# A change to a kernel

A Trainium2 kernel in raw Bass. Each change is traced through the code before it is run; then its result is given, and at the end why.

## The inputs

From the reference program:

~~~python
D_MODEL = 1024
BATCH = 1
SEQ = 256
DEPTH = 2
SSM_HEAD_DIM = 64
SSM_HEADS = D_MODEL // SSM_HEAD_DIM
SSM_WIDTH = SSM_HEADS * SSM_HEAD_DIM
SSM_GROUPS = 2
SSM_STATE = 128
SSM_CONV = 7
SSM_CHUNK = 128
ATTN_HEAD_DIM = 64
ATTN_HEADS = D_MODEL // ATTN_HEAD_DIM
ATTN_KV_HEADS = ATTN_HEADS // 4
ATTN_WIDTH = ATTN_HEADS * ATTN_HEAD_DIM
KV_WIDTH = ATTN_KV_HEADS * ATTN_HEAD_DIM
WINDOW = 128
ATTN_BLOCK = 128
KEY_SPAN = ATTN_BLOCK + 2 * WINDOW
REL_BUCKETS = 32
REL_MAX_DIST = 128
MIX_WIDTH = SSM_WIDTH + ATTN_WIDTH
D_FF = 256 * ((8 * D_MODEL // 3 + 255) // 256)
FFN_CONV = 3
NORM_EPS = 1e-6
BC_WIDTH = SSM_GROUPS * SSM_STATE
CONV_CH = SSM_WIDTH + 2 * BC_WIDTH
Z_END = SSM_WIDTH
XBC_END = Z_END + CONV_CH
DT_END = XBC_END + 2 * SSM_HEADS
Q_END = DT_END + ATTN_WIDTH
K_END = Q_END + KV_WIDTH
IN_COLS = K_END + KV_WIDTH
DEPTH_2 = 4
N_MIXERS = 4
N_CONV_LAYERS = (DEPTH_2 + 3) // 4
N_HGRN_LAYERS = (DEPTH_2 + 2) // 4
N_MLSTM_LAYERS = (DEPTH_2 + 1) // 4
def setup_inputs(seed=0):
    out = dict(first_inputs(seed))
    for name, value in second_inputs(seed + 1).items():
        if name != "x":
            out[name + "_2"] = value
    return out
def setup_inputs(seed=0):
    import zlib
    import numpy as np
    out = dict(_drawn_inputs(seed))
    spreads = {}
    factors = {'conv_b': 3.465,
     'attn_sink': 8.0,
     'ffn_conv_b': 7.838,
     'ffn_conv_b_2': 6.284,
     'cc_b_pw1_2': 8.0,
     'cc_dw_b_2': 7.736,
     'cc_ln_g_2': 5.485,
     'cc_ln_b_2': 8.0,
     'cc_b_pw2_2': 3.581,
     'hg_lb_logits_2': 8.0,
     'hg_norm_g_2': 8.0,
     'ml_conv_b_2': 8.0,
     'ml_w_gates_2': 6.057,
     'ml_norm_g_2': 7.621,
     'ml_skip_2': 8.0}
    for name, (base, spread) in spreads.items():
        noise = np.random.default_rng([zlib.crc32(name.encode()), seed]).standard_normal(out[name].shape)
        drawn = base * np.exp(spread * noise) if base else spread * noise
        out[name] = jnp.asarray(drawn.astype(out[name].dtype))
    for name, factor in factors.items():
        out[name] = (out[name] * factor).astype(out[name].dtype)
    return out
~~~

## The kernel

This version passes the check below. Parts that the changes do not touch are left out, as marked.

~~~python
import itertools
from contextlib import ExitStack
import numpy as np
import concourse.bass as bass
from concourse import mybir
F32 = mybir.dt.float32
I32 = mybir.dt.int32
ALU = mybir.AluOpType
ACT = mybir.ActivationFunctionType
AX = mybir.AxisListType.X
P = 128
T = 256
NT = T // P
D = 1024
KD = D // P
# ... lines 16 to 27 left out
DFF = 2816
FT = DFF // P
L1, L2 = 2, 4
# ... lines 31 to 50 left out
RING = 5
# ... lines 52 to 54 left out
ADA_COLS = 6 * D // P
ADA_UNITS = 6 * D // UC
FAST_FROM = 2
FAST_GATES = False
FORM_SLOTS = 4
# ... lines 60 to 90 left out
class Signals:
    def __init__(self, sem):
# ... lines 93 to 108 left out
        self.unit_used = sem("unit_used")
# ... lines 110 to 223 left out
        self.form_first = sem("form_first")
        self.form_third = sem("form_third")
        self.form_last = sem("form_last")
        self.tform_ready = sem("tform_ready")
        self.mid_ready = sem("mid_ready")
        self.mid_read = sem("mid_read")
        self.corner_read = sem("corner_read")
def weight_plan(a):
    phases, units, jobs = {}, [0], [0]
    def job(phase, sources):
        made = []
        for src, kt in sources:
# ... lines 236 to 252 left out
    for l in range(L1):
# ... lines 254 to 271 left out
        made = [[] for _ in parts]
# ... lines 273 to 324 left out
def build(nc, a, out):
    with ExitStack() as ctx:
        def sb(name, shape, dt=F32):
            return ctx.enter_context(nc.sbuf_tensor("sb_" + name, [P] + shape, dt))
        def sem(name):
            return ctx.enter_context(nc.semaphore(name))
# ... lines 331 to 368 left out
        ada = sb("ada", [L2, ADA_COLS])
        lb = sb("lb", [2, KD])
        lnp = sb("lnp", [2, 4, KD])
        bmean = sb("bmean", [2 * L2])
# ... lines 373 to 377 left out
        small = sb("small", [256])
# ... lines 379 to 393 left out
        L = [ctx.enter_context(nc.psum_tensor(f"job_bank{i}", [P, 512], F32)) for i in range(4)]
        M = [ctx.enter_context(nc.psum_tensor(f"mix_bank{i}", [P, 512], F32)) for i in range(4)]
        s = Signals(sem)
        unit_in = [sem(f"unit_in{i}") for i in range(RING)]
        ada_in = [sem(f"ada_in{i}") for i in range(ADA_RING)]
        bank_read = [sem(f"bank_read{i}") for i in range(4)]
# ... lines 400 to 419 left out
        first_w = small[:, 128:128 + KD]
# ... lines 421 to 423 left out
        ms_tok = small[:, 80:80 + NT]
        rs_tok = small[:, 84:84 + NT]
# ... lines 426 to 435 left out
        mx = small[:, 0:48].rearrange("p (v b e j) -> p v b e j", b=2, e=2, j=NT)
        ffn = Place(keep.at)
        fact = ffn(FT, T)
# ... lines 439 to 444 left out
        wforms = arena[:, 0:FORM_SLOTS * FORMS * half_k * P]\
            .rearrange("p (s f k c) -> p s f k c", f=FORMS, k=half_k, c=P)
        assert FORM_SLOTS * FORMS * half_k * P <= keep.at
        hform = t2[:, :, :].rearrange("p k t -> p (k t)").rearrange("p (f k c) -> p f k c", f=4, c=P)
        wide = ada_w.rearrange("p u k c -> p (u k c)")
        fform = [wide[:, 4 * P * 4 * i:4 * P * (4 * i + kt // 2)].rearrange("p (f k c) -> p f k c", f=4, c=P)
                 for i, kt in enumerate((8, 8, 6))]
# ... lines 452 to 458 stand in the diff
        assert cc.at <= keep.at
        cc = Place(keep.at)
        cc_gate = cc(KD, T)
        cc_u = cc(KD, CC_U)
        cc_v = cc(KD, T)
        cc_u4 = cc(CC_PE_TILES, 4, CC_U4)
        hg = Place(0)
# ... lines 466 to 472 left out
        hms = small[:, 96:112]
# ... lines 474 to 476 left out
        lbe = hg(L2, KD)
        lbs = small[:, 160:160 + 4 * KD].rearrange("p (l k) -> p l k", k=KD)
# ... lines 479 to 492 left out
        ml_ct = small[:, 64:64 + NT * ML_HEADS].rearrange("p (j h) -> p j h", h=ML_HEADS)
        sbk = Place(0)
        sb_q, sb_k, sb_v, sb_o = sbk(KD, T), sbk(KD, T), sbk(NT, D), sbk(KD, T)
        sb_z, sb_ee, sb_sp = ([sbk(2, 3, P) for _ in range(2)] for _ in range(3))
        sb_a = [sbk(2, 3, P) for _ in range(PAIRS)]
        fin_g, fin_b = fin_rows[:, 0:D], fin_rows[:, D:2 * D]
        fin_v = small[:, 128:160].rearrange("p (v j) -> p v j", j=NT)
        def fin_bank(k, j):
            b = [L[job[0] % 4] for job in glu_jobs(2, L2 - 1)[2]]
# ... lines 502 to 506 left out
        PC = {n: PAR0[n] for n, _ in PAR_ROWS}
        def pcol(name, at):
            return par[:, PC[name] + at:PC[name] + at + 1]
        def slot(unit):
            return ring[:, unit % RING, :, :]
        landed, got, units = {}, [0] * RING, []
        for _, made in jobs:
            for unit, src, kt in made:
                units.append((unit, src, kt))
        for unit, src, kt in sorted(units, key=lambda u: u[0]):
            got[unit % RING] += 16 * len(pieces(slot(unit), src))
            landed[unit] = got[unit % RING]
        def pair(bank):
            return bank[:, :].rearrange("p (t n) -> p t n", t=2)
        def quad(bank):
            return bank[:, :].rearrange("p (t n) -> p t n", t=4)
        def done_units(job):
            return job[1][-1][0] + 1
        def read_out(eng, job):
            eng.wait_ge(bank_read[job[0] % 4], job[0] // 4 + 1)
        def glu_jobs(stack, l):
            up = plan[((f"glu{stack}", l), "up")]
            return up[0::2], up[1::2], plan[((f"glu{stack}", l), "down")]
# ... lines 530 to 536 stand in the diff
        def form_slot(unit):
            return wforms[:, form_no[unit] % FORM_SLOTS, :, :, :]
        def form_free(eng, unit):
            if form_no[unit] >= FORM_SLOTS:
                eng.wait_ge(s.unit_used, fast_units[form_no[unit] - FORM_SLOTS][0] + 1)
        def tform_no(l, u=None):
            return 3 * (4 * (l - FAST_FROM) + (0 if u is None else u + 1))
        def corners(unit, kt):
            w, n = slot(unit), kt // 2
            return w[:, 0:n, 0:P], w[:, n:kt, 0:P], w[:, 0:n, P:UC], w[:, n:kt, P:UC]
        def products(eng, stack, l, i):
            if stack == 1:
                read_out(eng, glu_jobs(1, l)[1][i])
            else:
                eng.wait_ge(s.act_ready, FT // 2 * l + i + 1)
# ... lines 552 to 571 left out
        def _(sp):
# ... lines 573 to 588 left out
            held = plan["pw1"][-1][1][-1][0] + RING
            for unit, src, kt in sorted(units, key=lambda u: u[0]):
                if unit == held:
# ... lines 592 to 600 left out
                if unit >= RING:
                    sp.wait_ge(s.unit_used, unit - RING + 1)
                for dst, part in pieces(slot(unit)[:, 0:kt, 0:width(src)], src):
                    sp.dma_start(dst, part).then_inc(unit_in[unit % RING], 16)
# ... lines 605 to 611 left out
        def _(pool):
            count = [0]
            def step(ins):
                count[0] += 1
                ins.then_inc(s.pool_step, 1)
                pool.wait_ge(s.pool_step, count[0])
# ... lines 618 to 719 left out
                    src = bass.AP(dw_dram.tensor, r * KD, [[row, 32], [32 * row, 4], [1, CC_W4]])
                    pool.dma_start(cc_w4[32 * r:32 * r + 32, :, :], src).then_inc(s.dw4_in, 16)
            def tap_weights():
                pool.wait_ge(s.dw4_in, 64)
                for n in range(CC_PE_TILES):
                    m = CC_DVE_TILES + n
                    taps = cc_w4[:, :, m:m + 4 * (CC_ROUNDS - 1) * KD + 1:4 * KD].rearrange("p g j -> p j g")
# ... lines 727 to 738 stand in the diff
                    ssd_rows(layer)
                pool.wait_ge(s.tail_x, 2 * layer + 1)
                if layer == L2 - 1:
                    gate_loads()
                if layer == L1 - 1:
                    tap_loads()
                for c in range(ADA_UNITS):
                    if layer == L1 - 1 and c == 8:
                        tap_weights()
                    if layer == L2 - 1 and c == 8:
# ... lines 749 to 761 left out
                                             blk_mask[:, :].unsqueeze(2).to_broadcast([P, P // BLK, BLK]), ALU.mult)
                ins.then_inc(s.bd_ready, 1)
            pool.wait_ge(s.rows_ready, L1 + 1)
            pool.dma_start(ml_dram.rearrange("h (r t) -> h r t", t=T), ml_row[0:ML_HEADS, 5:7, :])\
                .then_inc(s.row_out, 16)
            pool.wait_ge(s.row_out, 16 * (L1 + 1))
            for b in range(2):
# ... lines 769 to 780 stand in the diff
            def parts(job, rhs, ready=None, tokens=False):
                j, made = job
                bank = pair(L[j % 4])
                if j >= 4:
                    pe.wait_ge(bank_read[j % 4], j // 4)
                k0, kn = 0, sum(kt for _, _, kt in made)
                for unit, src, kt in made:
                    pe.wait_ge(unit_in[unit % RING], landed[unit])
                    w = slot(unit)
                    n = width(src)
                    for t in range(1 if n < UC else 2):
                        for k in range(kt):
# ... lines 793 to 801 left out
                            mm = pe.matmul(o, st, mv, start=(k0 + k == 0 and t == 0), stop=(k0 + k == kn - 1),
                                           skip_group_check=True)
                            if k == kt - 1 and t == (0 if n < UC else 1):
                                mm.then_inc(s.unit_used, 1)
                            yield
                    k0 += kt
            def fill(stream, n=None):
                for _ in itertools.islice(stream, n):
# ... lines 810 to 827 left out
            def half_steps(job, rhs, half, ready=None, bank=None, hooks={}):
                j, made = job
                if half == 0 and j >= 4:
                    pe.wait_ge(bank_read[j % 4], j // 4)
                o = pair(L[j % 4] if bank is None else bank)
                c = slice(half * P, (half + 1) * P)
                k0, kn = 0, sum(kt for _, _, kt in made)
                issued = 0
                for unit, _, kt in made:
                    if half == 0:
                        pe.wait_ge(unit_in[unit % RING], landed[unit])
                    w = slot(unit)
                    order = itertools.product(range(kt), range(2)) if ready else\
                        ((k, t) for t in range(2) for k in range(kt))
                    for k, t in order:
                        if ready and t == 0:
                            ready(k0 + k)
                        mm = pe.matmul(o[:, t, c], w[:, k, t * P:(t + 1) * P], rhs(k0 + k)[:, c],
                                       start=(k0 + k == 0 and t == 0 and (half == 0 or bank is not None)),
                                       stop=(k0 + k == kn - 1), skip_group_check=True)
# ... lines 848 to 850 left out
                        if half and issued == 2 * (k0 + kt):
                            mm.then_inc(s.unit_used, 1)
# ... lines 853 to 858 left out
            def quarter(o, st, mv, first=False):
                n = mv.shape[1]
                for k in range(n):
                    mm = pe.matmul(o, st[:, k, :], mv[:, k, :], start=(first and k == 0), stop=(k == n - 1),
                                   skip_group_check=True)
                return mm
            def first_products(job, u, rows, forms, n_t):
                j, made = job
                unit, _, kt = made[u]
                bank, f = quad(L[j % 4]), form_no[unit]
                if u == 0 and j >= 4:
                    pe.wait_ge(bank_read[j % 4], j // 4)
                pe.wait_ge(unit_in[unit % RING], landed[unit])
                a11, _, a21, _ = corners(unit, kt)
                quarter(bank[:, 3, :], a11, rows[:, 0:kt // 2, 0:P], u == 0)
                pe.wait_ge(s.form_first, f + 1)
                pe.wait_ge(s.tform_ready, n_t + 1)
                quarter(bank[:, 1, :], form_slot(unit)[:, 0, 0:kt // 2, :], forms[:, 0, :, :])
                pe.wait_ge(s.form_third, f + 1)
                pe.wait_ge(s.tform_ready, n_t + 2)
                mm = quarter(bank[:, 2, :], a21, forms[:, 2, :, :])
                if u == len(made) - 1:
                    mm.then_inc(s.mid_ready, 1)
            def cross_products(job, u, rows):
                unit, _, kt = job[1][u]
                _, a12, _, _ = corners(unit, kt)
                quarter(quad(L[job[0] % 4])[:, 0, :], a12, rows[:, kt // 2:kt, 0:P])
            def last_products(job, u, rows, forms, n_t, cross=True):
                unit, _, kt = job[1][u]
                bank = quad(L[job[0] % 4])
                _, _, _, a22 = corners(unit, kt)
                if u == 0:
                    pe.wait_ge(s.mid_read, fast_no[job[0]] + 1)
                if cross:
                    cross_products(job, u, rows)
                pe.wait_ge(s.form_last, form_no[unit] + 1)
                pe.wait_ge(s.tform_ready, n_t + 3)
                sums = form_slot(unit)
                quarter(bank[:, 3, :], sums[:, 1, 0:kt // 2, :], forms[:, 1, :, :])
                quarter(bank[:, 1, :], sums[:, 2, 0:kt // 2, :], rows[:, kt // 2:kt, P:T])
                quarter(bank[:, 2, :], a22, forms[:, 3, :, :]).then_inc(s.unit_used, 1)
            def x_sums(half):
                c = slice(half * P, (half + 1) * P)
                pe.wait_ge(s.acc_ready, due(s.acc_ready))
                pe.matmul(M[half][:, 0:P], ones[:, :], t1[:, 2, c], start=True, stop=True, skip_group_check=True)
            def square_sums(norm, half):
# ... lines 905 to 907 left out
                pe.matmul(M[half][:, at:at + P], ones[:, :], t1[:, 0, c], start=(norm != "mean"), stop=True,
                          skip_group_check=True).then_inc(s.stat_ready, 1)
            def whole_sums(half):
# ... lines 911 to 915 left out
                pe.matmul(M[1][:, c], pick[:, 0, :], part, start=(half == 0), stop=True, skip_group_check=True)
                pe.matmul(M[1][:, T + half * P:T + (half + 1) * P], pick[:, 1, :], part, start=False, stop=True,
                          skip_group_check=True).then_inc(s.stat_ready, 1)
# ... lines 919 to 957 left out
            def last_tail(jobs_, rhs):
# ... lines 959 to 964 left out
                pe.wait_ge(s.tail_x, 2 * L1 + 2 * L2)
                turn_final((6, 7), (1,)).then_inc(s.fin_turned, 1)
            def fast_glu(l, before, ns):
                gates, values, downs = glu_jobs(2, l)
# ... lines 969 to 971 left out
                held = None
                for job in ups[2:]:
                    if job[0] in fast_no:
                        first_products(job, 0, *over_h)
                        if held:
                            last_products(held, 0, *over_h)
                        held = job
# ... lines 979 to 981 left out
                    if held:
                        last_products(held, 0, *over_h)
                        held = None
                    fill(stream)
                def over_f(u):
                    return fact[:, 8 * u:min(8 * u + 8, FT), :], fform[u], tform_no(l, u)
# ... lines 988 to 1008 stand in the diff
                for u in range(3):
                    last_products(d1, u, *over_f(u))
                last = l == L2 - 1
                if last:
                    read_out(pe, d0)
                    turn_final((0, 1), range(NT))
                first_products(d2, 1, *over_f(1))
                first_products(d2, 2, *over_f(2))
                def row_of(k):
                    return fact[:, k, :]
                tail = half_steps(d3, row_of, 0)
                fill(tail, 2 * KD)
                for u in range(3):
                    last_products(d2, u, *over_f(u))
                if last:
                    read_out(pe, d1)
# ... lines 1025 to 1028 left out
                if last:
                    last_tail(downs, row_of)
                else:
                    tail_rest(downs, row_of, "mean")
            def glu(stack, l, before, ns):
                gates, values, downs = glu_jobs(stack, l)
                if stack == 2 and l >= FAST_FROM:
# ... lines 1036 to 1057 left out
                project(downs, lambda k: fact[:, k, :], act_first, kind, 1, conditioning if cond else None)
# ... lines 1059 to 1063 left out
            pe.transpose(L[1][:, 0:L1 * KD], rows[0:L1 * KD, 0, :], ident[0:L1 * KD, 0:L1 * KD]).then_inc(s.x_turned, 1)
# ... lines 1065 to 1070 left out
            for j in range(NT):
                pe.wait_ge(s.rstd_tok, 2 + j)
                mm = pe.matmul(L[2][:, j * P:(j + 1) * P], ones[:, :], rs_diag[:, j, :], start=True, stop=True)
            mm.then_inc(s.x_turned, 1)
            pe.wait_ge(s.early_rows_in, 16 * (EARLY_LOADS - 1))
            for b in range(EARLY_BATCHES):
                mm = turn_rows(b, L[3], b)
# ... lines 1078 to 1087 left out
            def first_sums():
# ... lines 1089 to 1093 left out
                pe.matmul(M[2][:, 0:2 * L2 * KD], ones[:, :],
                          par[:, PC["post_ln_b_2"]:PC["post_ln_b_2"] + 2 * L2 * KD],
                          start=True, stop=True).then_inc(s.rel_turned, 1)
            for l in range(L1):
# ... lines 1098 to 1107 left out
                else:
                    xbc_jobs = plan[("xbc", l)]
                    heads(xbc_jobs[:4] + plan[("dt", l)] + xbc_jobs[4:], "square", glu_jobs(1, l - 1)[2], 1)
# ... lines 1111 to 1155 left out
                def gated_stats(g):
                    j = out1[g][0]
                    pe.wait_ge(bank_read[j % 4], j // 4)
# ... lines 1159 to 1188 left out
                def attn_out(p):
# ... lines 1190 to 1192 left out
                    else:
                        pe.wait_ge(bank_read[out1[-1][0] % 4], out1[-1][0] // 4)
                    for kt in range(NT):
                        for e in range(2):
                            g = p // 4 * 2 + e
                            mm = pe.matmul(out_bank[e * HD:(e + 1) * HD, 0:T], v1[:, kt, g * HD:(g + 1) * HD],
                                           ptbuf[:, p % 2, e, kt, :], start=(kt == 0), stop=(kt == NT - 1),
                                           skip_group_check=True)
# ... lines 1201 to 1203 left out
                def mixed_part(i, u):
                    j, made = out1[i]
                    bank = pair(L[j % 4])
                    unit = made[u][0]
                    if u == 0:
                        pe.wait_ge(bank_read[j % 4], j // 4)
                        if i < GROUPS:
                            pe.wait_ge(s.gstd_ready, GROUPS * l + i + 1)
                    pe.wait_ge(unit_in[unit % RING], landed[unit])
                    for t in range(2):
                        for k in range(KD):
# ... lines 1215 to 1219 left out
                            mm = pe.matmul(bank[:, t, :], slot(unit)[:, k, t * P:(t + 1) * P], mixed(u * KD + k),
                                           start=(u == 0 and k == 0 and t == 0), stop=(u == 1 and k == KD - 1),
                                           skip_group_check=True)
                            if k == KD - 1 and t == 1:
                                mm.then_inc(s.unit_used, 1)
# ... lines 1225 to 1413 left out
            def mixed_pair(n):
# ... lines 1415 to 1437 left out
                if n == 0:
                    pe.matmul(M[3][:, 0:T], zero_row[:, 0:P], ml_xc[:, 0, :], start=True, stop=False,
                              skip_group_check=True)
# ... lines 1441 to 1472 left out
            def ml_values(i):
# ... lines 1474 to 1479 left out
                pe.matmul(M[1][:, 0:T], ones[:, :], ml_s[:, i % 2, 0, :], start=True, stop=False,
                          skip_group_check=True)
                pe.matmul(M[1][:, P:T], ones[:, :], ml_s[:, i % 2, 1, P:T], start=False, stop=True,
                          skip_group_check=True)
                for k in range(4):
                    o = pair(M[2 + k // 2])[:, k % 2, :]
                    c0 = (4 * i + k) * P
                    pe.matmul(o, ml_v[:, 0, c0:c0 + P], ml_s[:, i % 2, 0, :], start=(k % 2 == 0), stop=False,
                              skip_group_check=True)
                    mm = pe.matmul(o[:, P:T], ml_v[:, 1, c0:c0 + P], ml_s[:, i % 2, 1, P:T], start=False, stop=True,
                                   skip_group_check=True)
# ... lines 1491 to 1530 left out
            def later_sums(g):
# ... lines 1532 to 1534 left out
                for e in range(2):
                    bank, sp_ = quad(M[2 + e]), sb_sp[g % 2][:, e, :, :]
                    pe.matmul(bank[:, 0:2, :], from_s[:, :], sp_[:, 0:2, :], start=True, stop=False,
                              skip_group_check=True)
                    pe.matmul(bank[:, 1, :], ones[:, :], sp_[:, 2, :], start=False, stop=True, skip_group_check=True)
                    mm = pe.matmul(bank[:, 2, :], from_s[:, :], sp_[:, 2, :], start=False, stop=True,
                                   skip_group_check=True)
                mm.then_inc(s.la_ready, 1)
            def stick_out(g):
# ... lines 1544 to 1550 left out
                for e in range(2):
                    hd = slice((2 * g + e) * HD, (2 * g + e + 1) * HD)
                    pe.matmul(o[e][:, 0:T].rearrange("p (t n) -> p t n", t=2), sb_v[:, 0, hd], sb_a[g][:, e, 0:2, :],
                              start=True, stop=False, skip_group_check=True)
                for e in range(2):
                    hd = slice((2 * g + e) * HD, (2 * g + e + 1) * HD)
                    mm = pe.matmul(o[e][:, P:T], sb_v[:, 1, hd], sb_a[g][:, e, 2, :], start=False, stop=True,
                                   skip_group_check=True)
# ... lines 1559 to 1561 left out
            heads(sb_first[:3], "mean", glu_jobs(2, 2)[2], 1)
# ... lines 1563 to 1581 left out
        def _(act):
            due = Due()
            count = [0]
            def step(ins):
                count[0] += 1
                ins.then_inc(s.act_step, 1)
            def settle():
                act.wait_ge(s.act_step, count[0])
            def out_of(job, dst, func=ACT.Copy):
                act.wait_ge(s.unit_used, done_units(job))
                act.activation(dst, pair(L[job[0] % 4]), func).then_inc(bank_read[job[0] % 4], 1)
# ... lines 1593 to 1625 left out
            def keep_mid(job):
                n = fast_no[job[0]]
                act.wait_ge(s.mid_ready, n + 1)
                if n >= 2:
                    read_out(act, fast_jobs[n - 2])
                act.activation(parts_kept[:, n % 2, 0:3 * P], L[job[0] % 4][:, P:4 * P], ACT.Copy).then_inc(s.mid_read, 1)
            def keep_corner(job):
                act.wait_ge(s.unit_used, done_units(job))
                act.activation(parts_kept[:, fast_no[job[0]] % 2, 3 * P:4 * P], L[job[0] % 4][:, 3 * P:4 * P], ACT.Copy)\
                   .then_inc(s.corner_read, 1)
            def fast_glu(l):
                gates, values, downs = glu_jobs(2, l)
# ... lines 1638 to 1641 left out
                held = None
                act.wait_ge(s.pads_ready, due(s.pads_ready))
                for i, (g, u) in enumerate(zip(gates, values)):
                    for at, job in ((0, g), (2, u)):
                        if job[0] in fast_no:
                            keep_mid(job)
                            if held:
                                keep_corner(held)
                            if at == 0 and i > 1:
                                pass
                            held = job
                            continue
                        if held:
                            keep_corner(held)
                            held = None
                        if at == 0 and i >= 2:
                            products(act, 2, l, i - 2)
                        out_of(job, fraw[:, i % 2, at:at + 2, off:off + T])
                    if i:
                        gate(i - 1)
                if held:
                    keep_corner(held)
# ... lines 1664 to 1671 stand in the diff
                keep_mid(d2)
                squares(1)
                keep_corner(d2)
                squares(2)
            def early_square(jobs_, i):
                read_out(act, jobs_[i])
                square_pair(i, slice(0, T))
# ... lines 1679 to 1691 left out
            def glu(stack, l):
                gates, values, downs = glu_jobs(stack, l)
# ... lines 1694 to 1707 left out
                gate(FT // 2 - 1)
# ... lines 1709 to 1718 left out
            act.activation(first_w, L[1][:, 0:KD], ACT.Copy).then_inc(s.x_ready, 1)
            for b in range(4):
                act.wait_ge(s.x_turned, 2 + b)
                act.activation(x[:, 2 * b:2 * b + 2, :], pair(M[b]), ACT.Copy).then_inc(s.x_ready, 1)
            act.wait_ge(s.par_turned, 1)
            act.activation(par[:, 0:EARLY_BATCHES * P], L[3][:, 0:EARLY_BATCHES * P], ACT.Copy).then_inc(s.par_cols, 1)
# ... lines 1725 to 1730 left out
            for l in range(L1):
                if l:
                    rms(glu_jobs(1, l - 1)[2], 1)
# ... lines 1734 to 1762 left out
                for g in range(GROUPS):
                    act.wait_ge(s.cb_ready, GROUPS * l + g + 1)
                    step(act.activation(cbw[:, g, :, :], pair(M[2 + g]), ACT.Copy))
# ... lines 1766 to 1778 left out
                def keep_q(i):
                    job = plan[("q", l)][i]
                    act.wait_ge(s.unit_used, done_units(job))
                    act.activation(q1[:, 2 * i:2 * i + 2, :], pair(L[job[0] % 4]), ACT.Copy, scale=float(HD) ** -0.5)\
                       .then_inc(bank_read[job[0] % 4], 1)
# ... lines 1784 to 1845 left out
            for i in range(KD // 2):
                gj = plan["pw1"][2 * i]
                act.wait_ge(s.unit_used, done_units(gj))
# ... lines 1849 to 1851 left out
                ins.then_inc(bank_read[gj[0] % 4], 1)
# ... lines 1853 to 1909 left out
            for b in range(4):
                act.wait_ge(s.kd_turned, b + 1)
                act.activation(hkt[:, :, b * 2 * P:(b + 1) * 2 * P], pair(M[b]), ACT.Copy).then_inc(s.kd_read, 1)
# ... lines 1913 to 1936 left out
            def keep_pair(n):
                m = 2 * n
                for i, dst in enumerate((ml_v[:, :, m * P:(m + 2) * P], ml_qk[:, :, m, :], ml_qk[:, :, m + 1, :])):
                    act.wait_ge(s.mq_ready, 3 * n + i + 1)
                    act.activation(dst, pair(M[i]), ACT.Copy).then_inc(s.mq_read, 1)
# ... lines 1942 to 1962 left out
            for b in range(2):
                act.wait_ge(s.mdm_ready, b + 1)
                for i in (2 * b, 2 * b + 1):
                    d0, d1, floor = ml_stab[:, i, 0, :], ml_d1[:, i, :], ml_stab[:, i, 1, :]
# ... lines 1967 to 1970 left out
            def keep_head(i):
# ... lines 1972 to 1977 left out
                act.activation(ml_q[:, 4 * i + 2:4 * i + 4, :], pair(M[3]), ACT.Copy).then_inc(s.mn_read, 1)
# ... lines 1979 to 2037 left out
            def final_keep(ks, j):
                bank, _ = fin_bank(ks[0], j)
# ... lines 2040 to 2064 left out
        def _(vec):
            due = Due()
            count = [0]
            def step(ins):
                count[0] += 1
                ins.then_inc(s.vec_step, 1)
            def settle():
                vec.wait_ge(s.vec_step, count[0])
# ... lines 2073 to 2126 left out
            def gate_col(l, which, k):
                at = (3 * which + 2) * KD + k
                return ada[:, l, at:at + 1]
            def gated_to_x(job, i, l, which):
                vec.wait_ge(s.unit_used, done_units(job))
                for t in range(2):
# ... lines 2133 to 2136 left out
                    if t:
                        ins.then_inc(bank_read[job[0] % 4], 1)
# ... lines 2139 to 2151 left out
            def tail_done(job, half):
                if half == 0:
                    vec.wait_ge(s.half_done, due(s.half_done))
                else:
                    vec.wait_ge(s.unit_used, done_units(job))
            def gated_tail(jobs_, ns, half, l, which, ms=None):
                c = slice(half * P, (half + 1) * P)
                for n, job in enumerate(jobs_[-ns:]):
# ... lines 2160 to 2163 left out
                    for t in range(2):
# ... lines 2165 to 2167 left out
                        if t and half == 0:
                            ins.then_inc(bank_read[job[0] % 4], 1)
# ... lines 2170 to 2173 left out
            def centre_half(half, v, sum_x, sum_sq):
# ... lines 2175 to 2181 left out
                vec.scalar_tensor_tensor(out=rstd[:, hi], in0=sum_sq, scalar=1.0 / D, in1=red[:, hi],
                                         op0=ALU.mult, op1=ALU.subtract).then_inc(s.var_ready, 1)
# ... lines 2184 to 2273 left out
            def add_to_x(job, i):
                vec.wait_ge(s.unit_used, done_units(job))
                vec.tensor_tensor(x[:, 2 * i:2 * i + 2, :], x[:, 2 * i:2 * i + 2, :], pair(L[job[0] % 4]), ALU.add)\
                   .then_inc(bank_read[job[0] % 4], 1)
            def add_tail(jobs_, ns, half):
                c = slice(half * P, (half + 1) * P)
                for n, job in enumerate(jobs_[-ns:]):
# ... lines 2281 to 2284 left out
                    if half == 0:
                        ins.then_inc(bank_read[job[0] % 4], 1)
# ... lines 2287 to 2334 left out
            def ada_finish(l):
                vec.wait_ge(s.ada_turned, ada_n[0] // ADA_UNITS)
                b = PC["ada_b_2"] + l * ADA_COLS
                for t in range(2):
                    turned = M[3][:, UC + t * P:UC + (t + 1) * P].rearrange("p (j r) -> p r j", j=4)
                    step(vec.tensor_tensor(ada[:, l, :].rearrange("p (r j t) -> p t r j", j=4, t=2)[:, t, :, :],
# ... lines 2341 to 2344 left out
                for c in (KD, 4 * KD):
                    step(vec.tensor_scalar(ada[:, l, c:c + 2 * KD], ada[:, l, c:c + 2 * KD], 1.0, None, ALU.add))
# ... lines 2347 to 2349 left out
            def first_columns():
                step(vec.tensor_scalar(lnp[:, 1, 0, :], ada[:, 0, KD:2 * KD], 1.0 / ALPHA, None, ALU.mult))
                step(vec.tensor_copy(lnp[:, 1, 1, :], ada[:, 0, 0:KD]))
                step(vec.tensor_scalar(lnp[:, 1, 2, :], pcols("final_norm_w", 0), ALPHA, None, ALU.mult))
                step(vec.tensor_tensor(lnp[:, 1, 3, :], pcols("cc_b_pw2_2", 0), ada[:, 0, 2 * KD:3 * KD], ALU.mult))
                settle()
            def glu(stack, l):
                gates, values, downs = glu_jobs(stack, l)
                cond = stack == 1 or l < 2
                wname, bname = ("ffn_conv_w", "ffn_conv_b") if stack == 1 else ("ffn_conv_w_2", "ffn_conv_b_2")
                width = FT if stack == 1 else 2 * FT
# ... lines 2361 to 2366 left out
                def chain(i, q):
                    c = 2 * i + q % 2 + (FT if q >= 2 else 0)
# ... lines 2369 to 2371 left out
                for i, (g, u) in enumerate(zip(gates, values)):
# ... lines 2373 to 2380 left out
                    if stack == 1:
                        vec.wait_ge(s.unit_used, done_units(u))
                        vec.tensor_tensor(fact[:, 2 * i:2 * i + 2, :], fcv[:, i % 2, 0:2, :], pair(L[u[0] % 4]),
                                          ALU.mult).then_inc(bank_read[u[0] % 4], 1)
                    else:
                        vec.tensor_tensor(fact[:, 2 * i:2 * i + 2, :], fcv[:, i % 2, 0:2, :], fcv[:, i % 2, 2:4, :],
# ... lines 2387 to 2389 left out
                if stack == 2 and l < L2 - 1:
                    norm_columns(2 * l + 1)
                for i, job in enumerate(downs[:-1]):
# ... lines 2393 to 2398 left out
                    else:
                        gated_to_x(job, i, l, 1)
                        if l < L2 - 1:
                            gather(job, i)
                if stack == 1 and l == 0:
                    rms_tail(downs, 1, pcols("norm1_w", KD), h, s.h_ready)
                    due(s.h_ready, 2 * KD)
                elif stack == 1:
                    first_columns()
                    rms_tail(downs, 1, lnp[:, 1, 2, :], x, s.xc_ready)
                    due(s.xc_ready, 2 * KD)
                elif l < L2 - 1:
                    post_norm(downs, 1, 2 * l + 1)
                else:
                    final_norm(downs)
                if cond:
                    ada_finish(l if stack == 1 else l + 2)
                if stack == 2 and l < L2 - 1:
                    rescale_x(2 * l + 1)
            def branch_out(name, ns, n):
# ... lines 2419 to 2422 left out
                post_norm(plan[name], ns, n)
                if n // 2 < FAST_FROM:
                    rescale_x(n)
            def weight_forms(unit, kt):
                a11, a12, a21, a22 = corners(unit, kt)
                f = [form_slot(unit)[:, i, 0:kt // 2, :] for i in range(FORMS)]
                vec.wait_ge(unit_in[unit % RING], landed[unit])
# ... lines 2430 to 2449 stand in the diff
                vec.wait_ge(s.mid_read, n + 1)
                step(vec.tensor_tensor(v[:, 4 * P:5 * P], v[:, 0:P], v[:, P:2 * P], ALU.add))
                vec.wait_ge(s.corner_read, n + 1)
                settle()
                return v[:, 2 * P:4 * P], v[:, 3 * P:5 * P], L[job[0] % 4]
# ... lines 2455 to 2467 stand in the diff
                step(vec.scalar_tensor_tensor(out=x0, in0=bank[:, 0:T], scalar=g0, in1=x0, op0=ALU.mult, op1=ALU.add))
                vec.scalar_tensor_tensor(out=x1, in0=bank[:, T:2 * T], scalar=g1, in1=x1, op0=ALU.mult, op1=ALU.add)\
# ... lines 2470 to 2476 stand in the diff
                def chain(i, q):
                    c = 2 * i + q % 2 + (FT if q >= 2 else 0)
                    return (fcv[:, i % 2, q, :], [fraw[:, i % 2, q, j:j + T] for j in range(FFN_TAPS)],
                            [pcol("ffn_conv_w_2", (l * FFN_TAPS + j) * 2 * FT + c) for j in range(FFN_TAPS)],
                            pcol("ffn_conv_b_2", l * 2 * FT + c))
                vec.memset(fraw[:, :, :, 0:2], 0.0).then_inc(s.pads_ready, 1)
                own(s.pads_ready, due(s.pads_ready))
                more_forms(1)
                vec.wait_ge(s.h_ready, due(s.h_ready, 0) + 2 * KD)
                row_forms(h[:, :, :], hform)
# ... lines 2487 to 2493 stand in the diff
                            join_tiles(job, *(fraw[:, i % 2, q + t, FFN_TAPS - 1:FFN_TAPS - 1 + T] for t in range(2)))
                        read_out(vec, job)
                        convolve([chain(i, q), chain(i, q + 1)], [None, s.gconv_ready] if q == 0 else None)
                        if q == 0:
                            due(s.gconv_ready)
                            more_forms(1)
                        elif FAST_GATES:
                            more_forms(1)
                    settle()
# ... lines 2503 to 2508 stand in the diff
                        row_forms(fact[:, k0:min(k0 + 8, FT), :], fform[i // 4])
# ... lines 2510 to 2516 stand in the diff
                if l < L2 - 1:
                    post_norm(downs, 1, 2 * l + 1)
                    rescale_x(2 * l + 1)
                else:
                    final_norm(downs)
            vec.wait_ge(s.x_in[1], 16)
            vec.tensor_tensor_reduce(out=t1[:, 4:8, :].rearrange("p k t -> p (k t)"), in0=x_tok[:, 1, :],
# ... lines 2524 to 2532 left out
            def first_h():
                vec.wait_ge(s.x_turned, 6)
                step(vec.tensor_copy(rstd[:, 0:T], L[2][:, 0:T]))
# ... lines 2536 to 2540 left out
            def first_rel():
# ... lines 2542 to 2547 left out
                vec.tensor_reduce(bmean[:, :], M[2][:, 0:2 * L2 * KD].rearrange("p (n k) -> p n k", k=KD), AX, ALU.add)\
# ... lines 2549 to 2551 left out
            lbm, lbt = small[:, 200:200 + KD], small[:, 210:210 + KD]
            def bound_logits():
                logits = par[:, PC["hg_lb_logits_2"]:PC["hg_lb_logits_2"] + L2 * KD].rearrange("p (l k) -> p l k", k=KD)
# ... lines 2555 to 2557 left out
                vec.tensor_tensor(lbs, logits, lbm.unsqueeze(1).to_broadcast([P, L2, KD]), ALU.subtract)\
                   .then_inc(s.lb_ready, 1)
            def bounds():
# ... lines 2561 to 2565 left out
                step(vec.tensor_tensor(lbs, lbs, lbt.unsqueeze(1).to_broadcast([P, L2, KD]), ALU.mult))
# ... lines 2567 to 2569 left out
                step(vec.tensor_tensor(lb[:, 0, :], lb[:, 0, :], lbs[:, 0, :], ALU.subtract))
# ... lines 2571 to 2575 left out
            for l in range(L1):
# ... lines 2577 to 2583 left out
                def rates():
# ... lines 2585 to 2587 left out
                    vec.wait_ge(s.unit_used, done_units(job))
                    vec.tensor_scalar(srow[0:32, 0, :], L[job[0] % 4][0:32, 0:T], dtb[0:32, l:l + 1], None, ALU.add)\
                       .then_inc(bank_read[job[0] % 4], 1)
# ... lines 2591 to 2787 left out
            def keep_u(i):
                gj, aj = plan["pw1"][2 * i:2 * i + 2]
                read_out(vec, gj)
                vec.wait_ge(s.unit_used, done_units(aj))
# ... lines 2792 to 2798 left out
                ins.then_inc(bank_read[aj[0] % 4], 1)
# ... lines 2800 to 2847 left out
            vec.tensor_tensor(chunks(he), chunks(hb), chunks(hb)[:, :, mid:mid + 1].to_broadcast(shape),
                              ALU.subtract).then_inc(s.b_ready, 1)
            vec.tensor_tensor(chunks(t2[:, :, :]), chunks(hb)[:, :, HG_CHUNK - 1:].to_broadcast(shape), chunks(hb),
                              ALU.subtract).then_inc(s.b_ready, 1)
# ... lines 2852 to 3082 left out
~~~

## The check

Each version is built for the chip and then run in the instruction-level simulator with its race detector on. The run must end, and the outputs must be finite and agree with the reference within bounds. A version can fail by a data race, a semaphore race, a deadlock, NaN or inf, wrong values, a read of memory that it has not written, or a refusal by the build. The simulator fills memory that was never written with NaN and refuses most reads of bytes that still belong to an earlier tile. The race detector takes semaphore waits and drains, with what follows from them, as order. Queue order serves between TensorE's matmuls and transposes, except in the row-tile case below; on another engine it does not order a compute instruction's write after an earlier compute instruction's read, whatever the distance. It also counts as data races, when nothing orders them, two engines on one PSUM bank and 32-partition quadrant, reads included; two matmuls from different row tiles of one tiling mode into one bank and quadrant; and two Pool instructions in which different Q7 cores both read or both write the same 16 partitions, the cores being counted from each operand's start partition. A wait on an engine's compute instruction covers its earlier compute instructions. Most reads of SBUF or PSUM bytes last written under another tensor's name are refused, padding included.

## Change 1, to the kernel above

~~~diff
--- before.py
+++ after.py
@@ -452,7 +452,6 @@
         fin_at = k1_at
         fin_rows = arena[:, fin_at:fin_at + 2 * D]
         parts_kept = arena[:, fin_at + 2 * D:fin_at + 2 * D + 2 * 5 * P].rearrange("p (b c) -> p b c", b=2)
-        ngate = small[:, 224:224 + KD]
         cc = Place(0)
         cc_w4 = cc(4, CC_W4)
         cc_st = cc(CC_PE_TILES, CC_ROUNDS * 4 * 32).rearrange("p n (j g c) -> p n j g c", g=4, c=32)
@@ -530,7 +529,10 @@
         def fast_up(l):
             gates, values, _ = glu_jobs(2, l)
             return [job for both in zip(gates[1:], values[1:]) for job in (both if FAST_GATES else both[1:])]
-        fast_jobs = [job for l in range(FAST_FROM, L2) for job in fast_up(l) + glu_jobs(2, l)[2][:-1]]
+        def fast_down(l):
+            d0, d1, d2, _ = glu_jobs(2, l)[2]
+            return [(d0[0], d0[1][:2]), d1, d2]
+        fast_jobs = [job for l in range(FAST_FROM, L2) for job in fast_up(l) + fast_down(l)]
         fast_no = {job[0]: n for n, job in enumerate(fast_jobs)}
         fast_units = [made for job in fast_jobs for made in job[1]]
         form_no = {unit: n for n, (unit, _, _) in enumerate(fast_units)}
@@ -727,12 +729,6 @@
                     shape = [P, CC_ROUNDS, 4, 32]
                     pool.tensor_tensor(cc_st[:, n, :, :, :], mask32[:, :].unsqueeze(1).unsqueeze(1).to_broadcast(shape),
                                        taps.unsqueeze(3).to_broadcast(shape), ALU.mult).then_inc(s.dw4_made, 1)
-            def third_forms(l):
-                for job in fast_up(l) + glu_jobs(2, l)[2][:-1]:
-                    for unit, _, kt in job[1]:
-                        a11, _, a21, _ = corners(unit, kt)
-                        pool.wait_ge(s.form_first, form_no[unit] + 1)
-                        pool.tensor_tensor(a21, a21, a11, ALU.add).then_inc(s.form_third, 1)
             n = 0
             for layer in range(L2):
                 if layer < L1:
@@ -769,12 +765,10 @@
                 src = bass.AP(ml_dram.tensor, b * 4 * T, [[0, P], [1, 4 * T]])
                 pool.dma_start(ml_stab[:, 2 * b:2 * b + 2, :, :].rearrange("p h r t -> p (h r t)"), src)\
                     .then_inc(s.quad_in[b], 16)
-            third_forms(2)
             pool.wait_ge(s.tail_x, 11)
             for dst, name in ((fin_g, "post_ln_g_2"), (fin_b, "post_ln_b_2")):
                 row = a[name].rearrange("a b c -> (a b) c")[2 * L2 - 1:2 * L2, :]
                 pool.dma_start(dst, row.to_broadcast([P, D])).then_inc(s.fin_in, 16)
-            third_forms(3)
         @block.tensor
         def _(pe):
             due = Due()
@@ -988,21 +982,29 @@
                 def made_to(pair):
                     products(pe, 2, l, pair)
                 d0, d1, d2, d3 = downs
+                d0_fast = fast_down(l)[0]
                 made_to(1)
-                first_products(d0, 0, *over_f(0))
+                first_products(d0_fast, 0, *over_f(0))
                 if held:
                     last_products(held, 0, *over_h)
                 made_to(5)
-                first_products(d0, 1, *over_f(1))
+                first_products(d0_fast, 1, *over_f(1))
                 made_to(7)
-                cross_products(d0, 0, over_f(0)[0])
-                cross_products(d0, 1, over_f(1)[0])
-                made_to(9)
-                first_products(d0, 2, *over_f(2))
+                cross_products(d0_fast, 0, over_f(0)[0])
+                cross_products(d0_fast, 1, over_f(1)[0])
+                for u in range(2):
+                    last_products(d0_fast, u, *over_f(u), cross=False)
                 first_products(d1, 0, *over_f(0))
-                made_to(10)
-                for u in range(3):
-                    last_products(d0, u, *over_f(u), cross=(u == 2))
+                pe.wait_ge(s.corner_read, fast_no[d0[0]] + 1)
+                unit, _, kt = d0[1][2]
+                pe.wait_ge(unit_in[unit % RING], landed[unit])
+                for k in range(kt):
+                    if k % 2 == 0:
+                        made_to(8 + k // 2)
+                    for t in range(2):
+                        mm = pe.matmul(pair(L[d0[0] % 4])[:, t, :], slot(unit)[:, k, t * P:(t + 1) * P],
+                                       fact[:, 16 + k, :], start=False, stop=(k == kt - 1), skip_group_check=True)
+                mm.then_inc(s.unit_used, 1)
                 first_products(d1, 1, *over_f(1))
                 first_products(d1, 2, *over_f(2))
                 first_products(d2, 0, *over_f(0))
@@ -1664,8 +1666,9 @@
                 gate(FT // 2 - 1)
                 d0, d1, d2, _ = downs
                 squares = (lambda n: None) if l == L2 - 1 else (lambda n: early_square(downs, n))
-                keep_mid(d0)
-                keep_corner(d0)
+                d0_fast = fast_down(l)[0]
+                keep_mid(d0_fast)
+                keep_corner(d0_fast)
                 keep_mid(d1)
                 squares(0)
                 keep_corner(d1)
@@ -2430,20 +2433,19 @@
                 form_free(vec, unit)
                 vec.tensor_tensor(f[0], a21, a22, ALU.add).then_inc(s.form_first, 1)
                 own(s.form_first, form_no[unit] + 1)
-                step(vec.tensor_tensor(f[1], f[0], a11, ALU.add))
-                settle()
-                vec.tensor_tensor(f[2], f[1], a12, ALU.add).then_inc(s.form_last, 1)
+                vec.tensor_tensor(a21, a11, a21, ALU.subtract).then_inc(s.form_third, 1)
+                step(vec.tensor_tensor(f[1], f[0], a11, ALU.subtract))
+                settle()
+                vec.tensor_tensor(f[2], a12, f[1], ALU.subtract).then_inc(s.form_last, 1)
             def row_forms(rows, forms):
                 n = rows.shape[1] // 2
                 b11, b12, b21, b22 = rows[:, 0:n, 0:P], rows[:, 0:n, P:T], rows[:, n:, 0:P], rows[:, n:, P:T]
-                vec.tensor_tensor(forms[:, 0, :, :], b11, b12, ALU.subtract).then_inc(s.tform_ready, 1)
+                vec.tensor_tensor(forms[:, 0, :, :], b12, b11, ALU.subtract).then_inc(s.tform_ready, 1)
                 vec.tensor_tensor(forms[:, 2, :, :], b22, b12, ALU.subtract).then_inc(s.tform_ready, 1)
                 own(s.tform_ready, due(s.tform_ready, 3) - 1)
-                step(vec.scalar_tensor_tensor(out=forms[:, 1, :, :], in0=forms[:, 0, :, :], scalar=-1.0, in1=b22,
-                                              op0=ALU.mult, op1=ALU.subtract))
-                settle()
-                vec.scalar_tensor_tensor(out=forms[:, 3, :, :], in0=forms[:, 1, :, :], scalar=-1.0, in1=b21,
-                                         op0=ALU.mult, op1=ALU.subtract).then_inc(s.tform_ready, 1)
+                step(vec.tensor_tensor(forms[:, 1, :, :], b22, forms[:, 0, :, :], ALU.subtract))
+                settle()
+                vec.tensor_tensor(forms[:, 3, :, :], b21, forms[:, 1, :, :], ALU.subtract).then_inc(s.tform_ready, 1)
             def add_mid(job):
                 n = fast_no[job[0]]
                 v = parts_kept[:, n % 2, :]
@@ -2455,13 +2457,12 @@
             def join_tiles(job, first, second):
                 upper, lower, bank = add_mid(job)
                 step(vec.tensor_tensor(first, bank[:, 0:T], upper, ALU.add))
-                vec.scalar_tensor_tensor(out=second, in0=bank[:, T:2 * T], scalar=-1.0, in1=lower, op0=ALU.mult,
-                                         op1=ALU.subtract).then_inc(bank_read[job[0] % 4], 1)
+                vec.tensor_tensor(second, bank[:, T:2 * T], lower, ALU.add).then_inc(bank_read[job[0] % 4], 1)
                 settle()
             def join_to_x(job, i, l):
                 upper, lower, bank = add_mid(job)
                 x0, x1 = x[:, 2 * i, :], x[:, 2 * i + 1, :]
-                g0, g1 = gate_col(l, 1, 2 * i), ngate[:, 2 * i + 1:2 * i + 2]
+                g0, g1 = gate_col(l, 1, 2 * i), gate_col(l, 1, 2 * i + 1)
                 step(vec.scalar_tensor_tensor(out=x0, in0=upper, scalar=g0, in1=x0, op0=ALU.mult, op1=ALU.add))
                 step(vec.scalar_tensor_tensor(out=x1, in0=lower, scalar=g1, in1=x1, op0=ALU.mult, op1=ALU.add))
                 settle()
@@ -2470,7 +2471,7 @@
                    .then_inc(bank_read[job[0] % 4], 1)
             def fast_glu(l, n):
                 gates, values, downs = glu_jobs(2, l)
-                todo = iter([made for job in fast_up(l) + downs[:-1] for made in job[1]])
+                todo = iter([made for job in fast_up(l) + fast_down(l) for made in job[1]])
                 def more_forms(count):
                     for unit, _, kt in itertools.islice(todo, count):
                         weight_forms(unit, kt)
@@ -2487,7 +2488,6 @@
                 if FAST_GATES:
                     more_forms(1)
                 rescale_x(n)
-                step(vec.tensor_scalar(ngate, ada[:, l, 5 * KD:6 * KD], -1.0, None, ALU.mult))
                 for i, (g, u) in enumerate(zip(gates, values)):
                     for q, job in ((0, g), (2, u)):
                         if job[0] in fast_no:
@@ -2503,6 +2503,8 @@
                     vec.wait_ge(s.sg_ready, due(s.sg_ready))
                     vec.tensor_tensor(fact[:, 2 * i:2 * i + 2, :], fcv[:, i % 2, 0:2, :], fcv[:, i % 2, 2:4, :],
                                       ALU.mult).then_inc(s.act_ready, 1)
+                    if i == FT // 2 - 1:
+                        more_forms(1)
                     if i in (3, 7, 10):
                         own(s.act_ready, FT // 2 * l + i + 1)
                         k0 = 8 * (i // 4)
@@ -2510,7 +2512,8 @@
                 if l < L2 - 1:
                     norm_columns(2 * l + 1)
                 for i, job in enumerate(downs[:-1]):
-                    more_forms(3 if i else FORM_SLOTS)
+                    more_forms((3, 2, 0)[i])
+                    vec.wait_ge(s.unit_used, done_units(job))
                     join_to_x(job, i, l)
                     if l < L2 - 1:
                         gather(job, i)
~~~

### Trace

1. The hunks, in diff order:
 - `ngate`, a view of `small`, goes away.
 - `fast_down(l)` is new. It cuts d0 to its first two units, and `fast_jobs`, `fast_no`, `fast_units` and `form_no` follow.
 - `third_forms` leaves Pool: its definition and both calls.
 - PE: d0 runs two fast units, then its third unit directly onto the same bank after `corner_read`.
 - Act: `keep_mid` and `keep_corner` take `d0_fast`.
 - Vector: `weight_forms` and `row_forms` change signs, and the a21 update moves here with `form_third`.
 - Vector: `join_tiles` and `join_to_x` change sign, and g1 is now a `gate_col`.
 - Vector: `todo` is shortened, the `ngate` step goes, one `more_forms(1)` is added at i = 10, the later counts become (3, 2, 0), and a `unit_used` wait precedes the join.

2. Signs.
 - Weights: f0 = a21+a22 = S1, a21 becomes a11−a21 = S3, f1 = S1−a11 = S2, f2 = a12−S2 = S4.
 - Rows: forms 0, 2, 1, 3 are T1 = b12−b11, T3 = b22−b12, T2 = b22−T1 and b21−T2.
 - Quads when mid is copied: q1 = S1T1, q2 = S3T3, q3 = a11b11 = P1.
 - Quads at the end: q0 = a12b21, q1 adds S4b22, q2 adds a22(b21−T2), q3 = P1+S2T2 = U2.
 - `add_mid` gives [P1, U2] and [U2, S1T1+S3T3]. Added to the bank, these give C11, C12, C21 and C22 with all signs positive. The values are right.

3. Direct third unit of d0. `pair` t=0 covers q0 and q1, and t=1 covers q2 and q3, so each product lands on its own C tile. The U2 copy was taken before these matmuls (`pe.wait_ge(s.corner_read, fast_no[d0[0]] + 1)`), so C21 does not count them twice. All four quads were written earlier, so `start=False` adds. Rows are 16..21 for kt = 6, guarded by `made_to(8)`, `made_to(9)` and `made_to(10)`. The unit is outside `fast_units`, so its slot is still raw.

4. In-place a21 on Vector. Could the write pass the f0 read? `own(s.form_first, form_no[unit] + 1)` stands between them, the same call that guarded the f0 read-back before. PE reads a21 only after `pe.wait_ge(s.form_third, f + 1)`. The slot is refilled only after `unit_used`, and PE has met `form_last` before that. All operands are in SBUF. This closes.

5. Form counts per layer: 10 values jobs + 2 + 3 + 3 = 18. One call before the loop and eleven in it give 12, the added one gives 13, and 3 + 2 + 0 gives 18. Vector and `form_no` use the same order.

6. Slots and ring, with v the unit of the last values job: d0 has v+1..v+3, d1 v+4..v+6, d2 v+7..v+9.
 - Form 12 (v+4) needs form 8, used before the last gate job ends. Its load needs `unit_used` ≥ v.
 - Form 14 (v+6) needs form 10, unit v+1, released by `last_products(d0_fast, 0)`.
 - Form 15 (v+7) needs form 11, unit v+2, released by `last_products(d0_fast, 1)`.
 - Forms 16 and 17 need v+4 and v+5, released by d1's last products.
 - `unit_used` rises in unit order: v+1, v+2, then v+3 by the direct product, then d1. `first_products(d1, 0)` adds none.
 
 No cycle appears in the printed waits.

7. Waits on d0. `mid_ready` now comes at u = 1, because `len(made)` is 2. Act's corner copy waits for `done_units(d0_fast)` = v+3, that is, for v+2 to be used. PE issues `first_products(d1, 0)` on another bank meanwhile. The direct writes follow `corner_read`, and the join waits for `unit_used` ≥ v+4. Corner read, direct write and join are ordered.

8. The `cross_products` calls are next. The new PE order is:
 `first_products(d0_fast, 1, *over_f(1))`
 `made_to(7)`
 `cross_products(d0_fast, 0, over_f(0)[0])`
 `cross_products(d0_fast, 1, over_f(1)[0])`
 then `last_products(..., cross=False)`, whose u = 0 trip contains `pe.wait_ge(s.mid_read, fast_no[job[0]] + 1)`.
 Before the change the u = 1 call did not raise `mid_ready`. That came at u = 2, after both cross calls. Now `if u == len(made) - 1: mm.then_inc(s.mid_ready, 1)` fires at u = 1, ahead of both.

9. What may Act do from that increment on? `keep_mid(d0_fast)` waits for `mid_ready` ≥ n+1 and, with n ≥ 2, for the read-out of `fast_jobs[n - 2]`, a values job already joined. It then reads `L[job[0] % 4][:, P:4 * P]`. The cross matmuls write columns 0:P of that same bank, on all 128 partitions. The columns are disjoint, but the check counts two engines on one bank and quadrant. The Trainium skill's PSUM page says the same of the chip: a TensorE write against a ScalarE read collides even on disjoint columns of a bank.

10. Does another wait order them? `made_to(7)` waits for `act_ready` ≥ 11l+8, posted by Vector for pair 7, well before Act's mid copy. So the matmuls are not held until after the read. In the other direction, Act has already waited for v's `unit_used` and for `gate(10)`, whose Vector input follows v's products. PE issues all of that before the cross calls. The `mid_ready` increment sits on a matmul older than the cross ones, so it does not cover them. The first wait to join the two sides is the `mid_read` wait, after both cross calls. In the ordinary path `last_products` takes `mid_read` first and calls `cross_products` after it, so only d0 is exposed. It happens in layers 2 and 3.

11. Remaining places. The removed Pool forms took `form_first` waits with them, but `pool.wait_ge(s.tail_x, 11)` still precedes the row loads. The line that posts `tail_x` there is left out. `gate_col(l, 1, 2 * i + 1)` indexes 5·KD+2i+1, the column that `ngate` negated. `ngate` has no remaining reader in the printed lines.

12. Forecast: arithmetic, counts and slot reuse hold. The first fault met should be in layer 2's down projection. PE's cross products into d0's bank and Act's `keep_mid` read of that bank have no order in either direction, whatever the timing. A data race on a PSUM bank is expected.

Verdict before the run: it fails with a data race (chance of passing: 4 in 100).

### Result

The version failed with a data race.

~~~text
PsumBankConflict: PSUM bank conflict (core 0): Activation READ(job_bank0) and the earlier PE WRITE(job_bank0) both use PSUM bank 0, partitions 0-31, and nothing orders them: the earlier instruction is PE instruction #6291 and engine Activation is only synchronized with PE instructions through #6283.
Prior Instruction I-8728 :  PE Matmult out=[dt.float32@job_bank0_set:[[512, 128], [1, 128]]] in=[dt.float32@sb_arena_set+9984:[[27130, 128], [1, 128]], dt.float32@sb_ring_set+1792:[[10240, 128], [1, 128]]] start_tensor_calc=False stop_tensor_calc=True tile_size=(128, 128) tile_position=(0, 0) 
Current Instruction I-12139 : ACT Activation wait:S[bank_read1]>=55 out=[dt.float32@sb_arena_set+24648:[[27130, 128], [1, 384]]] in=[dt.float32@job_bank0_set+128:[[512, 128], [1, 384]], 0, 1, 0] func=ActivationFunctionType.Copy  update:S[mid_read]++1
~~~

## Trying a fix

Steps 8 to 10 found this. The write #6291 into `job_bank0`, with its operand at ring offset 1792 (k = 7), is the last of eight cross matmuls. PE is covered only through #6283, the `mid_ready` matmul, when `keep_mid` reads columns 128 to 511. Taking `mid_read` before both cross calls cures it.

~~~diff
--- before.py
+++ after.py
@@ -991,8 +991,6 @@
                 first_products(d0_fast, 1, *over_f(1))
                 made_to(7)
-                cross_products(d0_fast, 0, over_f(0)[0])
-                cross_products(d0_fast, 1, over_f(1)[0])
                 for u in range(2):
-                    last_products(d0_fast, u, *over_f(u), cross=False)
+                    last_products(d0_fast, u, *over_f(u))
                 first_products(d1, 0, *over_f(0))
                 pe.wait_ge(s.corner_read, fast_no[d0[0]] + 1)
~~~

`last_products` at u = 0 takes `mid_read` before any write to the bank's first quad, and u = 1 follows in queue order, as for d1 and d2. Act's copy never depended on the cross products, so no cycle arises. The first write of that quad still finds its bits cleared, and sums are unchanged. The remaining risk is a second fault in left-out lines or in the new direct unit, though its `corner_read` and `unit_used` waits trace through. Chance of passing: 88 in 100.

The patched version passed the check.

The pass confirms that taking `mid_read` first closes the bank conflict and that nothing else in this version trips the check; it was not run on a chip. The patch cures the fault with no more order than needed. It gives up issuing the cross matmuls ahead of the `mid_read` wait. In the printed lines no caller passes the `cross` flag of `last_products` any longer, so it could go; the same slip shows nowhere else.

## Why change 1 failed

The rule is the checker's: two engines may not use one PSUM bank and quadrant unordered, whatever the columns. Before the change `mid_ready` came from `first_products(d0, 2, *over_f(2))`, issued after both cross calls, so Act's wait covered them.

A chip can be harmed too: the Trainium skill's PSUM page measured TensorE writes against ScalarE reads colliding even at disjoint columns, with wrong read data and an error status.

The trace in hindsight. The forecast was right. Steps 8 to 10 decided it.

One reason in step 10, "gate(10), whose Vector input follows v's products", is false in its likely reading: `s.gconv_ready` is passed to `convolve` for q == 0, the gate job, and the body of `gate` is left out. The wait on v's `unit_used` in `keep_corner(held)` stands without it. Step 3 is imprecise about what the `corner_read` wait prevents: a late corner copy would add the third unit's C22 product to both C12 and C21.

Recounted and right: 18 forms, the slot and ring needs, the signs. The patched version passed with these unchanged. Step 4 leans on `own`, whose body is left out, and step 11 on the unseen `tail_x` post.

To carry over. When a job's unit list is shortened and a semaphore is raised at its last unit, list the matmuls that used to precede that increment and now follow it, and check that the reader it releases is ordered with each one on the same PSUM bank and 32-partition quadrant, even at other columns.
